# A change to a kernel

A Trainium2 kernel in raw Bass. Each change is traced through the code before it is run; then its result is given, and at the end why.

## The inputs

From the reference program:

~~~python
D_MODEL = 1024
BATCH = 1
SEQ = 1024
DEPTH = 1
DEC_BATCH = 8
DEC_SEQ = 1
PAST_LEN = 1024
PAGE_SIZE = 128
A_HEADS = 4
A_DK = 128
A_DV = 128
A_WIDTH = A_HEADS * A_DK
A_CHUNK = 64
B_WIDTH = 512
B_BLOCKS = 8
B_BW = B_WIDTH // B_BLOCKS
CONV_W = 4
LRU_C = 8.0
C_HEADS = 8
C_KV_HEADS = 2
C_GROUP = C_HEADS // C_KV_HEADS
C_DH = 64
C_WIDTH = C_HEADS * C_DH
CMP_LEN = 32
CMP_STRIDE = 16
SLC_BLK = 64
SLC_TOPN = 16
WINDOW = 512
Q_BLK = 128
SLC_QBLK = 32
ROPE_THETA = 10000.0
ATT_SCALE = C_DH ** -0.5
N_BRANCH = 3
BR_WIDTH = 512
C_KV_COLS = 6 * C_KV_HEADS * C_DH
IN_SIZES = (A_WIDTH, A_WIDTH, A_WIDTH, A_WIDTH, B_WIDTH, B_WIDTH, C_WIDTH, C_KV_COLS, 3 * C_HEADS, C_WIDTH, N_BRANCH * D_MODEL)
N_IN = sum(IN_SIZES)
ALPHA = (2 * DEPTH) ** 0.25
BETA = (8 * DEPTH) ** -0.25
LN_EPS = 1e-5
NEG_INF = -1e30
FORCED_SCORE = 1e9
kernel_name = 'hybrid_hgrn2_rglru_nsa_decoder_step'
~~~

The reference program's inputs, by name, type and shape:

~~~text
x_prompt: float32 [1, 1024, 1024]
x_sample: float32 [8, 1, 1024]
c_prompt: float32 [1, 1024]
c_sample: float32 [8, 1024]
cache_nsa_kv: float32 [1, 80, 128, 4, 2, 64]
page_table: int32 [8, 8]
state_win_kv: float32 [1, 8, 512, 2, 2, 64]
state_hgrn: float32 [1, 8, 4, 128, 128]
state_rglru: float32 [1, 8, 512]
state_conv: float32 [1, 8, 3, 512]
ada_w: float32 [1, 1024, 3072]
ada_b: float32 [1, 3072]
w_in: float32 [1, 1024, 7960]
a_lb: float32 [1, 512]
a_norm_g: float32 [1, 512]
b_conv_w: float32 [1, 4, 512]
b_conv_b: float32 [1, 512]
b_gate_a_w: float32 [1, 8, 64, 64]
b_gate_a_b: float32 [1, 512]
b_gate_x_w: float32 [1, 8, 64, 64]
b_gate_x_b: float32 [1, 512]
b_lambda: float32 [1, 512]
c_cmp_pos: float32 [1, 2, 32, 64]
c_cmp_w1: float32 [1, 2, 2048, 64]
c_cmp_w2: float32 [1, 2, 64, 64]
w_branch: float32 [1, 3, 512, 1024]
w_out: float32 [1, 1024, 1024]
ln_g: float32 [1, 1024]
ln_b: float32 [1, 1024]
~~~

## The kernel

This version passes the check below. Parts that the changes do not touch are left out, as marked.

~~~python
import concourse.bass as bass
from concourse import mybir
F32 = mybir.dt.float32
F32R = mybir.dt.float32r
BF16 = mybir.dt.bfloat16
I32 = mybir.dt.int32
ALU = mybir.AluOpType
ACT = mybir.ActivationFunctionType
AX = mybir.AxisListType.X
MUL, ADD, SUB, MAX, MIN = ALU.mult, ALU.add, ALU.subtract, ALU.max, ALU.min
P = 128
D = 1024
KT = D // P
NS = 8
T = 1024
NT = T // P
TC = NS + T
CH = TC // 3
W = 512
HD = 64
NCMP = 63
C0 = 4 * W + 2 * W
CKV = C0 + W
CCG = CKV + 768
CCZ = CCG + 24
CMG = CCZ + W
ALPHA = 2.0 ** 0.25
EPS = 1e-5
SCALE = HD ** -0.5
NEG = -1e30
LRU_C = 8.0
LEVELS = [64, 32, 16, 8, 4, 2, 1]
ND = 6
XR = 128 * 2
BASE = 16512
END = (229368 - BASE) // 4
O_H = 0
O_G = O_H + 2 * KT * TC
O_CS = O_G + 1272
O_RAW = O_CS + 2328
O_W = O_RAW + 3 * 1024
O_F = O_W + 8192
# ... lines 43 to 60 left out
    def rope(pos):
        ang = (pos.astype(np.float32)[:, None] * inv[None, :]).astype(np.float32)
        c, s = np.cos(ang), np.sin(ang)
        return np.concatenate([c, c, s, -s], 1).astype(np.float32)
# ... lines 65 to 82 left out
class Ring:
    def __init__(self, nc, ctx, name, slots):
        self.full = ctx.enter_context(nc.semaphore(name + "_full"))
        self.free = ctx.enter_context(nc.semaphore(name + "_free"))
        self.p, self.c = 0, 0
        self.p0, self.c0 = 0, 0
        self.pslots = self.cslots = slots
    def restart_filling(self, slots):
        self.p0, self.pslots = self.p, slots
    def restart_emptying(self, slots):
        self.c0, self.cslots = self.c, slots
    def acquire(self, eng):
        if self.p - self.p0 >= self.pslots:
            eng.wait_ge(self.free, self.p - self.pslots + 1)
        self.p += 1
        return (self.p - self.p0 - 1) % self.pslots
    def take(self, eng):
        self.c += 1
        eng.wait_ge(self.full, self.c)
        return (self.c - self.c0 - 1) % self.cslots
class Steps:
    def __init__(self, eng, own):
        self.eng, self.own, self.n = eng, own, {}
    def fire(self, ins, sem):
        ins.then_inc(sem, 1)
        self.n[sem.name] = self.n.get(sem.name, 0) + 1
        return self.n[sem.name]
    def mark(self, sem):
        self.eng.sem_inc(sem, 1)
        self.n[sem.name] = self.n.get(sem.name, 0) + 1
    def __call__(self, ins, sem=None):
        sem = sem or self.own
        self.eng.wait_ge(sem, self.fire(ins, sem))
# ... lines 116 to 131 left out
UNITS = w_units()
U_CZ, U_A, U_B, U_M, U_O = 6, 8, 16, 20, 44
def attention_units():
    u = []
    for t in range(NT):
        u.append((0, t, 0, 0, 0, 4))
        for k in (1, 2):
            for hh in range(4):
                for g in range(2):
                    n = t + 1 if k == 1 else min(t + 1, 5)
                    u.append((k, t, hh, g, t + 1 - n, n))
    return u
AU = attention_units()
def score_banks(u):
    return [u % 4] if AU[u][1] < 4 else [2 * (u % 2), 2 * (u % 2) + 1]
def scores_before(u):
    users = [w for w in range(max(0, u - 4), u) if set(score_banks(w)) & set(score_banks(u))]
    return users[-1] if users else None
def scores_due(u):
    def ahead(w):
        return min(w + 2, len(AU) - 1) if w + 2 < len(AU) and AU[w + 2][1] < 4 else min(w + 1, len(AU) - 1)
    first = ahead(u - 1) + 1 if u else 1
    return range(first, ahead(u) + 1)
def layer_program(nc, ctx, a, o):
    def sb(name, off, shape, dt=F32, parts=P):
        n = 1
        for x in shape:
            n *= x
        size = n * (2 if dt == BF16 else 4)
        assert 4 * off + size <= 4 * END, (name, off, size)
        t = nc.alloc_sbuf_tensor_at(name, [parts] + list(shape), dt, offset=BASE + 4 * off)
        return t[tuple([slice(None)] * (len(shape) + 1))]
    def sem(name):
        return ctx.enter_context(nc.semaphore(name))
    ps = ctx.enter_context(nc.psum_tensor("ps", [P, 8, 512], F32))
    H = [sb("h_hi", O_H, [KT, TC], F32R), sb("h_lo", O_H + KT * TC, [KT, TC], F32R)]
    Hf = [x.bitcast(F32) for x in H]
    G = sb("const_g", O_G, [GN])
    ID = G[:, 0:128]
    o_ = O_G + GN
    MOD = sb("mod", o_, [24, 9]); o_ += 216
    PRM = sb("prm", o_, [60]); o_ += 64
    CST = sb("cst", o_, [4, 32]); o_ += 128
    G3 = sb("g3", o_, [NT, 24]); o_ += 192
    SM = sb("sm", o_, [2, 24]); o_ += 48
    NM = sb("nm", o_, [8]); o_ += 8
    CW = sb("cw", o_, [24]); o_ += 24
    PB = sb("posbias", o_, [2]); o_ += 8
    C8 = sb("c8", o_, [8]); o_ += 8
    LN = sb("ln", o_, [32]); o_ += 32
    KP = sb("pages", o_, [64], I32); o_ += 64
    POST = sb("post", o_, [64]); o_ += 64
    assert o_ <= O_CS, o_
    CS = sb("cs", O_CS, [1816], parts=NS)
    CSR = sb("csr", O_CS + 1816, [512], parts=NS)
    RAW = sb("w_raw", O_RAW, [3, 4, 256])
    WS = [[sb("w%d_%s" % (i, x), O_W + 4096 * i + 2048 * j, [8, 256], F32R) for j, x in enumerate(("hi", "lo"))]
          for i in range(2)]
    WX = [[sb("w%d_%s" % (i, x), O_F + 12384 + 4096 * (i - 2) + 2048 * j, [8, 256], F32R)
           for j, x in enumerate(("hi", "lo"))] for i in (2, 3)]
    def wslot(u):
        if u < U_O:
            return WS[u % 2]
        return (WS + WX)[u - U_O]
    XIN = sb("xin", O_F, [NT, D])
    ADW = sb("adw", O_F + 8192, [4, 8, 256])
    ADG = sb("adg", O_F, [4, 8, 256])
    HRAW = sb("hraw", O_F + 16384, [2, T])
    o_ = O_F + 18432
    XS = sb("xs", o_, [D], parts=NS)
    C9 = sb("c9", o_ + 1024, [D], parts=9)
    PRMR = sb("prmr", o_ + 2048, [P], parts=60)
    CSTR = sb("cstr", o_ + 2176, [W], parts=32)
    CT = sb("ct", O_F + 20224 + 1536, [8, 9])
    HRS = sb("hrs", o_ + 2760, [8, 8])
    POSR = sb("posr", o_ + 2832, [2, HD], parts=64)
    KV = sb("kv", O_F, [NT, 768])
    KTT = sb("kt", O_F + 6144, [4, T])
    QRT = sb("qrt", O_F + 10240, [4, T])
    CC = sb("const_c", O_F + 14336, [1792])
    QT = sb("qt", O_F + 16128, [4, T])
    o_ = O_F + 20224
    QTOK = sb("qtok", o_, [512])
    QRTOK = sb("qrtok", o_ + 512, [512])
    RTA = sb("rta", o_ + 1024, [256])
    RTB = sb("rtb", o_ + 1280, [256])
    HKV = sb("hkv", o_, [2, P])
    KCB = sb("kcb", o_ + 256, [P])
    PBA = sb("pba", o_ + 960, [2, P])
    CGT = sb("cgt", O_F + 5 * 768, [TC], parts=24)
    VCB = sb("vcb", o_ + 384, [P])
    W2B = sb("w2b", o_ + 512, [2, P])
    W1B = sb("w1b", O_W, [2, 32, P])
    PR = sb("pr", O_W, [3, 1024])
    PT = sb("pt", O_W + 3072, [2, 1024])
    SC = sb("sc", O_W + 5120, [512])
    TO = sb("to", O_W + 5632, [2, 512])
    W1S = sb("w1s", O_W + 6144, [2, 16, HD])
    o_ = O_F
    PG = sb("pg", o_, [2, 8, 256]); o_ += 4096
    PGC = sb("pgc", o_, [2, 4, 512]); o_ += 4096
    WR = sb("wr", o_, [2, 4, 256]); o_ += 2048
    CMT = sb("cmt", o_, [2, 2, 512]); o_ += 2048
    KST = sb("kst", o_, [T]); o_ += 1024
    KWT = sb("kwt", o_, [512]); o_ += 512
    O_SRW = o_
    SRW = sb("srw", o_, [1040], parts=8); o_ += 1040
# ... lines 239 to 241 left out
    HKS = sb("hks", o_, [2, 2 * NCMP], parts=64); o_ += 256
    KCS = sb("kcs", o_, [64]); o_ += 64
    VCS = sb("vcs", o_, [P], parts=64); o_ += 128
    PCS = sb("pcs", o_, [72], parts=8); o_ += 72
    SEL = sb("sel", o_, [112], parts=8); o_ += 112
    QBD = sb("qbd", o_, [2, 64]); o_ += 128
    NKT = sb("nkt", o_, [8]); o_ += 8
    PTS = sb("pts", o_, [112]); o_ += 112
    OTS = sb("ots", o_, [3, 64]); o_ += 192
# ... lines 251 to 254 left out
    NVR = sb("nvr", o_, [2, P], parts=1); o_ += 256
    assert o_ <= O_F + 16128
    EXQ = sb("exq", O_SRW, [512], parts=64)
    QROW = sb("qrow", O_SRW + 512, [2, P], parts=64)
    YF = sb("yf", O_F, [4, TC])
    SGZ = sb("sgz", O_F + 4128, [2, 512])
    YTK = sb("ytk", O_F + 5152, [2, 512])
    o_ = O_F + 6176
    CGX = sb("cgx", o_, [24], parts=64)
    GX = sb("gx", o_ + 24, [3], parts=64)
    CZX = sb("czx", o_ + 32, [512], parts=64)
    CZ1 = sb("cz1", o_ + 544, [64], parts=64)
    CZ2 = sb("cz2", o_ + 608, [64], parts=64)
    OSB = sb("osb", o_ + 672, [3, 64], parts=64)
    YSM = sb("ysm", o_ + 864, [512], parts=64)
    o_ = O_F
    LM = sb("lm", o_, [8, P], BF16); o_ += 512
    RM = sb("rm", o_, [T], BF16); o_ += 512
    ONES = sb("ones", o_, [P]); o_ += 128
    AS = []
# ... lines 275 to 279 left out
    XQ = sb("xq", o_, [2, 9, XR]); o_ += 2 * 9 * XR
    DD = sb("dd", o_, [ND, XR]); o_ += ND * XR
    EL = sb("el", o_, [2, 2]); o_ += 8
    SGA = sb("sga", o_, [TC]); o_ += TC
    MSK = sb("msk", o_, [8, P]); o_ += 1024
    STA = sb("sta", o_, [P]); o_ += 128
    KOT = sb("kot", o_, [2, P]); o_ += 256
    YA = sb("ya", o_, [TC]); o_ += TC
    assert o_ <= END, o_ - END
    CA = sb("const_a", O_F + 1152 + 5280, [2176])
    STS = sb("sts", O_CS, [NS, P])
    OT = sb("ot", O_CS + 1024, [TC])
    ATT = sb("att", O_CS + 2056, [2, P])
    YH = [sb("y_hi", O_F, [4, TC], F32R), sb("y_lo", O_F + 4 * TC, [4, TC], F32R)]
    o_ = O_F + 8 * TC
    BXP = sb("bxp", o_, [2, 8 + 3 + T]); o_ += 2 * 1040
    BZ = sb("bz", o_, [2, TC]); o_ += 2 * TC
    BU = sb("bu", o_, [2, TC]); o_ += 2 * TC
    BR = sb("br", o_, [TC]); o_ += TC
    BI = sb("bi", o_, [TC]); o_ += TC
    BA = sb("ba", o_, [TC]); o_ += TC
    BT = sb("bt", o_, [TC]); o_ += TC
    BHS = sb("bhs", o_, [TC]); o_ += TC
    GWB = sb("gwb", o_, [2, 2, P]); o_ += 512
    OCO = sb("oco", o_, [2, 32]); o_ += 64
    OCR = sb("ocr", o_, [4, P], parts=32); o_ += 512
    assert o_ <= END, o_ - END
    ACC = sb("acc", O_F + 8 * TC, [8, TC])
    o_ = O_F + 16 * TC
    SGM = sb("sgm", O_CS, [2, TC])
    TMM = sb("tmm", o_, [CH]); o_ += CH
    YST = sb("yst", o_, [TC * 2]); o_ += 2 * TC
    assert o_ <= END, o_ - END
    GB = sb("gb", O_CS, [D])
    GSR = sb("gsr", O_CS + 1024, [D], parts=9)
    XRL = sb("xrl", O_F, [3, D])
    RR = sb("rr", O_F + 3072, [2, D])
    YY = sb("yy", O_F + 5120, [2, D])
    LNG = sb("lng", O_F + 7168, [D])
    LNB = sb("lnb", O_F + 8192, [D])
    BST = sb("bst", O_F + 9216, [2, 6])
    BAG = sb("bag", O_F + 9232, [4])
    scratch = [nc.dram_tensor("y_spill%d" % n, [P, 4, TC], F32, kind="Internal").ap() for n in range(2)]
    win = a["w_in"][0]
    const_g, const_c, const_a = a["const_g"], a["const_c"], a["const_a"]
    ld = {n: sem("ld_" + n) for n in ("g", "x", "cc", "w1", "lng", "sts", "yst")}
    adw_in = [sem("adw_in%d" % i) for i in range(4)]
    w1_first, w1_before = adw_in[3], 48
    raw_in = [sem("raw_in%d" % i) for i in range(3)]
    gw_in = [sem("gw_in%d" % i) for i in range(2)]
# ... lines 330 to 336 left out
    kv_out = []
    def ring(name, slots):
        return Ring(nc, ctx, name, slots)
    ev = {}
    def e(name):
        if name not in ev:
            ev[name] = sem(name)
        return ev[name]
    halves_before = [0]
    for u in UNITS:
        halves_before.append(halves_before[-1] + u[2])
    act3 = ring("xt", 6)
    hraw_ring = ring("hraw", 2)
    p1 = ring("p1", 4)
    tq = ring("tq", 2)
    tr = ring("tr", 2)
    ta = ring("ta", 1)
    tv = ring("tv", 1)
    sa = ring("sa", 2)
    sv = ring("sv", 1)
    pz = ring("pz", 4)
    tz = ring("tz", 2)
    pq = ring("pq", 2)
    pf = ring("pf", 2)
    y_sent = [sem("y_sent%d" % i) for i in range(2)]
    yp = o["y_prompt"][0].rearrange("(t p) d -> p t d", p=P)
    def y_out(sp, t):
        sp.wait_ge(e("y_ready"), t + 1)
        if t:
            sp.dma_start(yp[:, t - 1], YY[:, t % 2]).then_inc(y_sent[t % 2], 16)
        else:
            sp.dma_start(o["y_sample"].rearrange("b t d -> (b t) d"), YY[0:8, 0]).then_inc(y_sent[0], 16)
    def yc_transposes(pe, t):
        pe.wait_ge(e("yc_tok"), t)
        b = tz.acquire(pe)
        for i in range(4):
            last = nc.tensor.transpose(ps[:, 4 + b, P * i:P * i + P], YTK[:, (t - 1) % 2, P * i:P * i + P], ID)
        last.then_inc(tz.full, 1)
    def yc_out(act, st, t):
        q = tz.take(act)
        st(nc.scalar.activation(YF[:, :, NS + P * (t - 1):NS + P * t], ps[:, 4 + q, :].rearrange("p (c t) -> p c t", c=4), ACT.Copy), tz.free)
    def a_items(h):
        plan = "F P0 P1 R0 P2 R1 P3 P4 R2 P5 R3 P6 P7 R4 P8 S R5 P9 R6 P10 R7 N P11".split()
        return [(x[0], int(x[1:] or 0)) for x in plan if (x[0] == "P" and h < 4) or (x[0] != "P" and h > 0)]
    block = ctx.enter_context(nc.Block())
    @block.sync
    def _(sp):
        total = [0]
        def out_dma(dst, src):
            sp.dma_start(dst, src).then_inc(outs, 16)
            total[0] += 16
# ... lines 388 to 401 left out
        adv = a["ada_w"][0].rearrange("(k p) n -> p k n", p=P)
        xv = a["x_prompt"][0].rearrange("(t p) d -> p t d", p=P)
        for i in range(8):
            if i >= 4:
                sp.wait_ge(e("ada_used"), i - 3)
            sp.dma_start(ADW[:, i % 4], adv[:, :, 256 * i:256 * i + 256]).then_inc(adw_in[i % 4], 16)
            sp.dma_start(XIN[:, i], xv[:, i]).then_inc(ld["x"], 16)
        half = [0]
        def load_half(u, hf):
            name, runs, nh = UNITS[u]
            n = half[0]
            half[0] += 1
            if n >= 3:
                sp.wait_ge(half_split, n - 2)
            c = 0
            for col, w in runs:
                if name.startswith("br"):
                    src = a["w_branch"][0, int(name[2])].rearrange("(k p) n -> p k n", p=P)[:, :, col:col + w]
                elif name == "out":
                    src = a["w_out"][0].rearrange("(k p) n -> p k n", p=P)[:, 4 * hf:4 * hf + 4, col:col + w]
                else:
                    src = win.rearrange("(k p) n -> p k n", p=P)[:, 4 * hf:4 * hf + 4, col:col + w]
                sp.dma_start(RAW[:, n % 3, :, c:c + w], src).then_inc(raw_in[n % 3], 16)
                c += w
        def load_unit(u):
            for hf in range(UNITS[u][2]):
                load_half(u, hf)
        load_unit(0)
        load_unit(1)
        sp.wait_ge(act3.full, 16)
        for i in range(4):
            sp.dma_start(ADG[:, i], adv[:, :, 2 * D + 256 * i:2 * D + 256 * i + 256]).then_inc(adw_in[i], 16)
        sp.wait_ge(e("h_ready"), 1)
        sp.dma_start(CC, const_c).then_inc(ld["cc"], 16)
        for u in range(2, 6):
            load_unit(u)
        def load_w1(c, sem_):
            for h in range(2):
                hp = slice(64 * h, 64 * h + 64)
                sp.dma_start(W1B[hp, c, :, hp], a["c_cmp_w1"][0, c].rearrange("(j d) o -> d j o", d=HD)).then_inc(sem_, 16)
# ... lines 442 to 470 left out
            def page(j):
                i = sp.value_load(KP[0:1, 8 * b + j:8 * b + j + 1], min_val=0, max_val=npool - 1)
                return cache[bass.ds(i, 1)]
# ... lines 474 to 505 left out
        def head_out(h):
            sp.wait_ge(e("ya_done"), h + 1)
            sp.dma_start(scratch[1][:, h], YA).then_inc(spilled, 16)
            out_dma(o["hgrn_sample"][0, :, h].rearrange("b k v -> k b v"), STS)
            out_dma(o["hgrn_prompt"][0, 0, h], STA)
            sp.wait_ge(outs, total[0])
            sp.wait_ge(spilled, 16 * (h + 2))
            sp.sem_inc(e("a_free"), 1)
            if h < 3:
                sp.dma_start(STS, a["state_hgrn"][0, :, h + 1].rearrange("b k v -> k b v")).then_inc(ld["sts"], 16)
# ... lines 516 to 546 left out
        for m in range(3):
            def y_in(hf):
                n = 2 * (m - 1) + hf
                if n:
                    sp.wait_ge(e("yst_used"), n)
                else:
                    sp.wait_ge(outs, total[0])
                sp.dma_start(YST, scratch[2 - m][:, 2 * hf:2 * hf + 2].rearrange("p c t -> p (c t)")).then_inc(ld["yst"], 16)
            for i in range(8):
                if m and i == 0:
                    y_in(0)
                if m or i > 1:
                    load_unit(U_M + 8 * m + i)
                if m and i == 0:
                    y_in(1)
        load_unit(U_O)
        sp.wait_ge(e("acc_split"), 1)
        for t in (LNG, a["ln_g"]), (LNB, a["ln_b"]):
            sp.dma_start(t[0], t[1][0:1].to_broadcast([P, D])).then_inc(ld["lng"], 16)
        for u in range(U_O + 1, U_O + 4):
            load_unit(u)
        for t in range(9):
            if t >= 3:
                sp.wait_ge(e("x_used"), t - 2)
            if t:
                sp.dma_start(XRL[:, t % 3], xv[:, t - 1]).then_inc(adw_in[t % 3], 16)
            else:
                sp.dma_start(XRL[0:8, 0], a["x_sample"].rearrange("b t d -> (b t) d")).then_inc(adw_in[0], 16)
            if t >= 2:
                y_out(sp, t - 2)
# ... lines 577 to 582 left out
    def _(pool):
        st = Steps(pool, own["pool"])
        n = [0]
        arrived = [0, 0, 0]
        def split_unit(u):
            for hf in range(UNITS[u][2]):
                split_half(u, hf)
# ... lines 590 to 627 left out
        def differences(h, q):
            S = AS[h % 2]
# ... lines 630 to 669 left out
    def _(pe):
        mm = nc.tensor.matmul
        def split_product(out, wt, ht, ks, wcols, hcols, w_is_lhs):
            last = None
            n = len(ks)
            for i, k in enumerate(ks):
                for j, (x, y) in enumerate(((0, 0), (0, 1), (1, 0))):
                    wa, ha = wt[x][:, k, wcols], ht[y][:, k, hcols]
                    l, r = (wa, ha) if w_is_lhs else (ha, wa)
                    last = mm(out, lhsT=l, rhs=r, start=(i == 0 and j == 0), stop=(i == n - 1 and j == 2))
            return last
        def weights(u):
            pe.wait_ge(half_split, halves_before[u + 1])
        def drain(*rings):
            for r in rings:
                if r.p:
                    pe.wait_ge(r.free, r.p)
        pe.wait_ge(ld["g"], (2 + 1 + 7 + 2 + 2) * 16)
        nc.tensor.transpose(ps[:, 7, 0:60], PRMR, ID[0:60, 0:60])
        for j in range(4):
            nc.tensor.transpose(ps[:, 7, 64 + 32 * j:96 + 32 * j], CSTR[:, P * j:P * j + P], ID[0:32, 0:32])
        for k in range(8):
            last = nc.tensor.transpose(ps[:, 7, 192 + 9 * k:201 + 9 * k], C9[:, P * k:P * k + P], ID[0:9, 0:9])
        last = nc.tensor.transpose(ps[:, 7, 448:512], POSR.rearrange("p h d -> p (h d)"), ID[0:64, 0:64])
        last.then_inc(e("cols_psum"), 1)
        pe.wait_ge(e("ct_ready"), 1)
        def modulation(i):
            pe.wait_ge(adw_in[i % 4], 16 * (i // 4 + 1))
            for j in (2 * i, 2 * i + 1):
                for k in range(8):
                    last = mm(ps[:, 6, 9 * j:9 * j + 9], lhsT=ADW[:, i % 4, k, P * (j % 2):P * (j % 2) + P],
                              rhs=CT[:, k, :], start=(k == 0), stop=(k == 7))
            last.then_inc(e("ada_used"), 1)
        for i in range(8):
            modulation(i)
        pe.wait_ge(ld["x"], 9 * 16)
        for d in range(8):
            dc = slice(P * d, P * d + P)
            last = nc.tensor.transpose(ps[:, 7, 320 + 8 * d:328 + 8 * d], XS[:, dc], ID[0:8, 0:8])
        last.then_inc(e("cols_psum"), 1)
        for d in range(8):
            dc = slice(P * d, P * d + P)
            for hf in range(2):
                b = act3.acquire(pe)
                for t in range(4):
                    last = nc.tensor.transpose(ps[:, b, P * t:P * t + P], XIN[:, 4 * hf + t, dc], ID)
                last.then_inc(act3.full, 1)
        drain(act3)
        pe.wait_ge(e("h_ready"), 1)
        def tok_cols(t):
            return slice(0, P) if t == 0 else slice(NS + P * (t - 1), NS + P * t)
        def transpose_q(t):
            pe.wait_ge(e("q_tok"), t)
            b = tq.acquire(pe)
            for i in range(4):
                last = nc.tensor.transpose(ps[:, 4 + b, P * i:P * i + P], QTOK[:, P * i:P * i + P], ID)
            last.then_inc(tq.full, 1)
            pe.wait_ge(e("q_roped"), t)
            b = tr.acquire(pe)
            for i in range(4):
                last = nc.tensor.transpose(ps[:, 6 + b, P * i:P * i + P], QRTOK[:, P * i:P * i + P], ID)
            last.then_inc(tr.full, 1)
        weights(1)
        for t in range(9):
            b = p1.acquire(pe)
            for half in range(2):
                last = split_product(ps[:, b, 256 * half:256 * half + 256], wslot(half), H, range(8),
                                     slice(0, 256), tok_cols(t), False)
            last.then_inc(p1.full, 1)
            if t >= 2:
                transpose_q(t - 1)
        pe.wait_ge(p1.full, 9)
        pe.sem_inc(w_used, 2)
        transpose_q(8)
        def transpose_k(u, t):
            if u == 3:
                pe.wait_ge(e("kv_tok"), t)
                b = tq.acquire(pe)
                for i in range(2):
                    last = nc.tensor.transpose(ps[:, 4 + b, P * i:P * i + P], KV[:, t - 1, P * i:P * i + P], ID)
                last.then_inc(tq.full, 1)
            else:
                c = 256 if u == 4 else 512
                pe.wait_ge(e("k_roped"), 8 * (u - 4) + t)
                b = tr.acquire(pe)
                nc.tensor.transpose(ps[:, 6 + b, 0:P], KV[:, t - 1, c:c + P], ID).then_inc(tr.full, 1)
        b = p1.acquire(pe)
        for j in range(8):
            if j % 2 == 0:
                pe.wait_ge(adw_in[j // 2], 48)
            for k in range(8):
                last = mm(ps[:, b, 9 * j:9 * j + 9], lhsT=ADG[:, j // 2, k, P * (j % 2):P * (j % 2) + P],
                          rhs=CT[:, k, :], start=(k == 0), stop=(k == 7))
        last.then_inc(p1.full, 1)
        weights(2)
        for c in range(3):
            b = p1.acquire(pe)
            last = split_product(ps[:, b, 0:CH], wslot(2), H, range(8), slice(0, P), slice(CH * c, CH * c + CH), True)
            last.then_inc(p1.full, 1)
        pe.wait_ge(p1.full, p1.p)
        pe.sem_inc(w_used, 1)
        pe.wait_ge(p1.free, p1.p)
        b = p1.acquire(pe)
        for t in range(9):
            c0, n = (0, NS) if t == 0 else (NS + P * (t - 1), P)
            last = nc.tensor.transpose(ps[0:n, b, 24 * t:24 * t + 24], CGT[:, c0:c0 + n], ID[0:24, 0:24])
        last.then_inc(p1.full, 1)
        for u in range(3, 6):
            weights(u)
            for t in range(9):
                b = p1.acquire(pe)
                last = split_product(ps[:, b, 0:256], wslot(u), H, range(8), slice(0, 256), tok_cols(t), False)
                last.then_inc(p1.full, 1)
                if t >= 2:
                    transpose_k(u, t - 1)
            pe.wait_ge(p1.full, p1.p)
            pe.sem_inc(w_used, 1)
            transpose_k(u, 8)
# ... lines 788 to 828 left out
        def transposes(u):
            k, t, hh, g, k0, n = AU[u]
            pe.wait_ge(e("p_exp"), u + 1)
            for c in range(0, n, 4):
                rg = ta if c == 0 else tv
                rg.acquire(pe)
                bank = 4 if c == 0 else 5
                for i in range(min(4, n - c)):
                    last = nc.tensor.transpose(ps[:, bank, P * i:P * i + P], PR[:, u % 3, P * (c + i):P * (c + i) + P], ID)
                last.then_inc(rg.full, 1)
            need.append((ta.p, tv.p))
# ... lines 840 to 859 left out
        NU = len(AU)
# ... lines 861 to 872 left out
        for x in range(2):
            nc.tensor.transpose(ps[:, 2, 64 * x:64 * x + 64], QROW[:, x, :], ID[0:64, 0:64])
        nc.tensor.transpose(ps[:, 2, 128:136], CS[:, 768:896], ID[0:8, 0:8]).then_inc(e("q_cols"), 1)
        pe.wait_ge(e("q_bd"), 1)
        def page_transposes(b, groups):
# ... lines 878 to 890 left out
        def hidden(b):
            pe.wait_ge(sa.free, 4 * b + 2)
            pe.wait_ge(sv.free, 3 * b + 2)
            if b:
                pe.wait_ge(e("s_gelu"), b)
            for c in range(2):
                for j in range(16):
                    last = mm(ps[0:64, 3, 128 * c:128 * c + 2 * NCMP], lhsT=W1S[:, c, j, :],
                              rhs=CMT[:, c, :, j:j + 8 * (NCMP - 1) + 1:8], start=(j == 0), stop=(j == 15))
            last.then_inc(e("s_hid"), 1)
# ... lines 901 to 904 left out
        for b in range(NS):
# ... lines 906 to 938 left out
            for i in range(3):
                nc.tensor.transpose(ps[:, 7, 484 + 8 * i:492 + 8 * i], PW8[:, P * i:P * i + P], ID[0:8, 0:8])
            nc.tensor.transpose(ps[:, 6, 0:8], PW8[:, 384:512], ID[0:8, 0:8]).then_inc(e("s_pt"), 1)
            pe.wait_ge(e("s_pts"), b + 1)
            mm(ps[:, 6, 8:16], lhsT=VCS[0:NCMP, :], rhs=PTS[0:NCMP, 0:8], start=True, stop=True)
# ... lines 944 to 974 left out
        def feature_group(rg, bank0, wt, wcols):
            for c in range(3):
                b = rg.acquire(pe)
                last = split_product(ps[:, bank0 + b, 0:CH], wt, H, range(8), wcols, slice(CH * c, CH * c + CH), True)
                last.then_inc(rg.full, 1)
# ... lines 980 to 1000 left out
        def a_levels(h, c):
            S = AS[h % 2]
# ... lines 1003 to 1014 left out
            if i >= 1:
                pe.wait_ge(e("kot_ready"), i)
            nc.tensor.transpose(ps[:, 2, 0:P], XQ[:, q % 2, 8, cc], ID).then_inc(e("kot_full"), 1)
        def a_output(h, c):
            S = AS[h % 2]
# ... lines 1020 to 1032 left out
        def a_sample(h):
            S = AS[h % 2]
# ... lines 1035 to 1046 left out
        def a_norm(h):
            for c in range(3):
                b = pf.acquire(pe)
                if c == 0:
                    pe.wait_ge(e("sq_ready"), h + 1)
                mm(ps[:, 3 + b, 0:CH], lhsT=ONES, rhs=YA[:, CH * c:CH * c + CH], start=True, stop=True).then_inc(pf.full, 1)
# ... lines 1053 to 1076 left out
        def columns_out(j):
            pe.wait_ge(e("oc_cols"), j + 1)
            nc.tensor.transpose(ps[0:20, 6, P * j:P * j + P], OCO[:, j % 2, 0:20], ID).then_inc(e("oc_rows"), 1)
        for j in range(5):
            if j < 4:
# ... lines 1082 to 1092 left out
            if j < 4:
                feature_group(act3, 0, wslot(U_B + j), slice(P, 2 * P))
                pe.wait_ge(act3.full, act3.p)
                pe.sem_inc(w_used, 1)
            if j >= 2:
# ... lines 1098 to 1101 left out
        for m in range(3):
            for dp in range(4):
                u = U_M + 8 * m + 2 * dp
                weights(u)
                for i in range(2):
                    feature_group(act3, 0, wslot(u), slice(P * i, P * i + P))
                    if i == 0:
                        continue
                    pe.wait_ge(act3.full, act3.p)
                    pe.sem_inc(w_used, 1)
                    weights(u + 1)
# ... lines 1113 to 1116 left out
                    for x in range(2):
                        for c in range(3):
                            b = tv.acquire(pe)
                            last = split_product(ps[:, 4 + b, 0:CH], wslot(u + 1), YH, range(4), slice(P * x, P * x + P),
                                                 slice(CH * c, CH * c + CH), True)
# ... lines 1122 to 1124 left out
                if dp == 3:
                    pe.sem_inc(e("y_used"), 1)
        drain(act3, tv)
        tv.restart_filling(4)
        for j in range(8):
            last = nc.tensor.transpose(ps[0:9, 6 + j // 4, P * (j % 4):P * (j % 4) + P], MOD[:, 16 + j, :], ID)
        last.then_inc(e("gate_psum"), 1)
        pe.wait_ge(e("gate_sbuf"), 1)
        for q in range(2):
            last = mm(ps[:, 4 + q, :], lhsT=ID[0:9, 8:9].to_broadcast([9, P]), rhs=GSR[:, 512 * q:512 * q + 512], start=True, stop=True)
        last.then_inc(e("gate_psum"), 1)
        pe.wait_ge(e("gate_sbuf"), 2)
        pe.wait_ge(e("acc_split"), 1)
        for t in range(9):
            for q in range(4):
                if t == 0:
                    weights(U_O + q)
                if q % 2 == 0:
                    b = tv.acquire(pe)
                last = split_product(ps[:, b, 256 * (q % 2):256 * (q % 2) + 256], wslot(U_O + q), H, range(8), slice(0, 256), tok_cols(t), False)
                if q % 2:
                    last.then_inc(tv.full, 1)
    @block.scalar
    def _(act):
        st = Steps(act, own["act"])
        A = nc.scalar.activation
        CP = ACT.Copy
# ... lines 1152 to 1162 left out
        for t in range(9):
# ... lines 1164 to 1166 left out
            else:
                if t == 1:
                    act.wait_ge(e("h_ready"), 1)
                if t >= 2:
                    act.wait_ge(e("q_roped"), t - 1)
# ... lines 1172 to 1174 left out
                st(A(dst, src, CP), e("q_tok"))
                st.mark(p1.free)
            if t >= 2:
                q = tq.take(act)
                st(A(QT[:, :, P * (t - 2):P * (t - 1)], ps[:, 4 + q, :].rearrange("p (h c) -> p h c", h=4), CP), tq.free)
        q = tq.take(act)
        st(A(QT[:, :, P * 7:P * 8], ps[:, 4 + q, :].rearrange("p (h c) -> p h c", h=4), CP), tq.free)
        def k_out(t):
            q = tq.take(act)
            st(A(KTT[:, 0:2, P * (t - 1):P * t], ps[:, 4 + q, 0:256].rearrange("p (h c) -> p h c", h=2), CP), tq.free)
        b = p1.take(act)
        for j in range(8):
            st(A(MOD[:, 16 + j, :], ps[:, b, 9 * j:9 * j + 9], ACT.Identity, bias=PRM[:, 16 + j:17 + j]), p1.free if j == 7 else None)
        for c in range(3):
            b = p1.take(act)
            st(A(CGT[:, CH * c:CH * c + CH], ps[0:24, b, 0:CH], CP), p1.free)
        b = p1.take(act)
        st(A(CS[:, 1280:1304], ps[0:8, b, 0:24], CP))
        st(A(G3, ps[:, b, 24:216].rearrange("p (t c) -> p t c", t=8), ACT.Sigmoid), p1.free)
        for u in range(3, 6):
            c = (u - 3) * 256
# ... lines 1196 to 1213 left out
        def exps(u):
            k, t, hh, g, k0, n = AU[u]
            act.wait_ge(e("nm_ready"), u + 1)
            if u >= 3:
                act.wait_ge(e("pv_done"), u - 2)
            if k == 0:
                st(A(PR[:, u % 3, 0:512], SC, ACT.Exp, scale=SCALE), e("p_exp"))
            else:
                s = score_banks(u)[0]
                src = ps[:, s:s + 2, :].rearrange("p b c -> p (b c)")[:, 0:P * n]
                st(A(PR[:, u % 3, 0:P * n], src, ACT.Exp, bias=NM[:, u % 4:u % 4 + 1], scale=SCALE,
                     accum_out=SM[:, t % 2, 8 * k + 2 * hh + g:8 * k + 2 * hh + g + 1]), e("p_exp"))
        def ta_out(u):
            n = min(4, AU[u][5])
            ta.take(act)
            if u >= 2:
                act.wait_ge(e("pv_done"), u - 1)
            st(A(PT[:, u % 2, 0:P * n], ps[:, 4, 0:P * n], CP), ta.free)
# ... lines 1232 to 1238 left out
        def keys_out(b, i):
            if b and i == 0:
                act.wait_ge(e("s_hid"), b)
            if b and i == 2:
                act.wait_ge(e("s_scored"), b)
            q = sa.take(act)
            st(A(dsts[i], ps[:, q, :], CP), sa.free)
# ... lines 1246 to 1278 left out
        def a_group(h, i):
            S = AS[h % 2]
# ... lines 1281 to 1306 left out
        def a_exps(h, q):
            S = AS[h % 2]
# ... lines 1309 to 1320 left out
        def a_key(i):
            act.wait_ge(e("kot_full"), i + 1)
            if i >= 2:
                act.wait_ge(e("chunk_full"), i - 1)
            st(A(KOT[:, i % 2], ps[:, 2, 0:P], CP), e("kot_ready"))
        def a_norm(h):
            act.wait_ge(e("ot_ready"), h + 1)
            if h:
                act.wait_ge(e("a_free"), h)
            st(A(YA, OT, ACT.Square), e("sq_ready"))
            for c in range(3):
                b = pf.take(act)
                st(A(YA[:, CH * c:CH * c + CH], ps[:, 3 + b, 0:CH], ACT.Ln, bias=G[:, GEPS:GEPS + 1], scale=1.0 / P), pf.free)
            st(A(YA, YA, ACT.Exp, scale=-0.5), e("rms_ready"))
# ... lines 1335 to 1402 left out
    def _(v):
        st = Steps(v, own["dve"])
        V = nc.vector
        tt, ts, stt, cp = V.tensor_tensor, V.tensor_scalar, V.scalar_tensor_tensor, V.tensor_copy
        def bc(x, shape):
            return x.to_broadcast(shape)
        v.wait_ge(e("cols_psum"), 1)
        st(cp(PRM, ps[:, 7, 0:60]))
        st(cp(POST, ps[:, 7, 448:512]))
        st(cp(CST, ps[:, 7, 64:192].rearrange("p (j c) -> p j c", j=4)))
        st(cp(CT, ps[:, 7, 192:264].rearrange("p (k c) -> p k c", k=8)), e("ct_ready"))
        v.wait_ge(e("lam_ln"), 1)
        st(ts(LN[:, 20:24], PRM[:, 56:60], -1.0, 0.0, MUL, MAX))
        st(tt(LN[:, 20:24], LN[:, 20:24], LN[:, 16:20], ADD))
        st(V.tensor_scalar_mul(C8[:, 0:4], LN[:, 20:24], -LRU_C))
        st(V.tensor_scalar_mul(C8[:, 4:8], LN[:, 20:24], LRU_C), e("prm8_ready"))
        v.wait_ge(e("ada_used"), 8)
        st(tt(MOD[:, 0:16, :], ps[:, 6, 0:144].rearrange("p (j c) -> p j c", c=9), bc(PRM[:, 0:16].unsqueeze(2), [P, 16, 9]), ADD))
        st(V.tensor_scalar_add(MOD[:, 8:16, :], MOD[:, 8:16, :], 1.0), e("mod_ready"))
        v.wait_ge(e("cols_psum"), 2)
        st(tt(HRS, ps[:, 7, 320:384].rearrange("p (d b) -> p d b", d=8), MOD[:, 8:16, 0:8], MUL))
        st(tt(HRS, HRS, MOD[:, 0:8, 0:8], ADD))
        st(cp(H[0][:, :, 0:8], HRS))
        st(tt(H[1][:, :, 0:8], HRS, Hf[0][:, :, 0:8], SUB))
        for d in range(8):
            s = hraw_ring.take(v)
            st(cp(H[0][:, d, NS:TC], HRAW[:, s, :]))
            st(tt(H[1][:, d, NS:TC], HRAW[:, s, :], Hf[0][:, d, NS:TC], SUB), hraw_ring.free)
        st.mark(e("h_ready"))
        def rope(dst, src, tab, n, sem_, parts=P):
            x = src.rearrange("p (h d) -> p h d", d=HD)
            y = dst.rearrange("p (h d) -> p h d", d=HD)
            ta_ = RTA[0:parts, 0:64 * n].rearrange("p (h d) -> p h d", d=HD)
            tb_ = RTB[0:parts, 0:64 * n].rearrange("p (h d) -> p h d", d=HD)
            tab = tab.unsqueeze(1)
            st(tt(ta_, x, bc(tab[:, :, 0:64], [parts, n, 64]), MUL))
            st(tt(tb_, x, bc(tab[:, :, 64:128], [parts, n, 64]), MUL))
            st(tt(y[:, :, 0:32], ta_[:, :, 0:32], tb_[:, :, 32:64], ADD))
            st(tt(y[:, :, 32:64], ta_[:, :, 32:64], tb_[:, :, 0:32], ADD), sem_)
        def qr_out(t):
            q = tr.take(v)
            st(cp(QRT[:, :, P * (t - 1):P * t], ps[:, 6 + q, :].rearrange("p (h c) -> p h c", h=4)), tr.free)
        v.wait_ge(ld["cc"], 16)
        for t in range(1, 9):
# ... lines 1447 to 1449 left out
            tab = CC[:, P * (t - 1):P * t]
            rope(QRTOK[:, 0:256], QTOK[:, 0:256], tab, 4, None)
            rope(QRTOK[:, 256:512], QTOK[:, 256:512], tab, 4, e("q_roped"))
            if t >= 2:
                qr_out(t - 1)
        qr_out(8)
        for u in (4, 5):
            c = 256 * (u - 3)
            def kr_out(t):
                q = tr.take(v)
                st(cp(KTT[:, u - 2, P * (t - 1):P * t], ps[:, 6 + q, 0:P]), tr.free)
            for t in range(1, 9):
                v.wait_ge(e("kv_tok"), 8 * (u - 3) + t)
                rope(KV[:, t - 1, c:c + P], KV[:, t - 1, c:c + P], CC[:, P * (t - 1):P * t], 2, e("k_roped"))
                if t >= 2:
                    kr_out(t - 1)
            kr_out(8)
        tab = G[0:8, GRP:GRP + 128]
        rope(CSR[:, 0:256], CS[:, 0:256], tab, 4, None, 8)
        rope(CSR[:, 256:512], CS[:, 256:512], tab, 4, None, 8)
        rope(CS[:, 768:896], CS[:, 768:896], tab, 2, None, 8)
        rope(CS[:, 1024:1152], CS[:, 1024:1152], tab, 2, e("cs_roped"), 8)
        st.mark(e("kv_done"))
# ... lines 1473 to 1490 left out
        NU = len(AU)
# ... lines 1492 to 1511 left out
        def tv_out(u):
            n = AU[u][5]
            if n > 4:
                tv.take(v)
                if u >= 2:
                    v.wait_ge(e("pv_done"), u - 1)
                st(cp(PT[:, u % 2, 512:P * n], ps[:, 5, 0:P * (n - 4)]), tv.free)
            if AU[u][0] == 0:
                t = AU[u][1]
                v.wait_ge(e("p_exp"), u + 1)
                st(V.reduce_sum(SM[:, t % 2, 0:8], PR[:, u % 3, 0:512].rearrange("p (h c) -> p h c", c=64), AX))
# ... lines 1523 to 1568 left out
        def keys_out(b, i):
            if b and i == 0:
                v.wait_ge(e("s_hid"), b)
            if b and i == 2:
                v.wait_ge(e("s_scored"), b)
            q = sv.take(v)
            st(cp(dsts[i], ps[:, 2 + q, :]), sv.free)
# ... lines 1576 to 1662 left out
        def a_group(h, i):
            S = AS[h % 2]
            c = i % 3
            cc = slice(CH * c, CH * c + CH)
            if i < 3 or i >= 9:
                n = 6 * h + (i if i < 3 else i - 6)
                v.wait_ge(e("sg_ready"), n + 1)
                st(tt(S["q" if i < 3 else "z"][:, cc], SGA[:, cc], ps[:, n % 2, 0:CH], MUL), pq.free)
            if i == 5:
                v.wait_ge(e("sp_ready"), h + 1)
                st(stt(S["b"], in0=S["b"], scalar=0.0, in1=SGA, op0=MIN, op1=SUB), e("a_lf"))
                st(V.tensor_tensor_scan(S["b"][:, NS:TC], RM, S["b"][:, NS:TC], 0.0, MUL, ADD), e("a_scan"))
        def a_factors(h, q):
            S = AS[h % 2]
# ... lines 1677 to 1690 left out
                    def r4(y):
                        return y.rearrange("p (n two m) -> p n two m", two=2, m=m)
# ... lines 1693 to 1700 left out
        def a_att(h, c):
            natt[0] += 1
            i = 8 * h + c
            v.wait_ge(e("att_full"), natt[0])
            st(tt(MSK, ps[:, 5:7, :].rearrange("p b (l t) -> p (b l) t", t=P), LM, MUL), e("att_masked"))
            if i >= 2:
                v.wait_ge(e("chunk_full"), i - 1)
            st(V.reduce_sum(ATT[:, i % 2], MSK.rearrange("p l t -> p t l"), AX), e("att_ready"))
        def a_chunk(h, c):
            i = 8 * h + c
            v.wait_ge(e("chunk_full"), i + 1)
            if c == 0 and h:
                v.wait_ge(e("a_free"), h)
            st(cp(OT[:, NS + P * c:NS + P * c + P], ps[:, 7, P:2 * P]))
            if c == 0:
                st(cp(STA, ps[:, 7, 2 * P:3 * P]), e("s_ready"))
            else:
                st(stt(STA, in0=STA, scalar=EL[:, (4 * h + c // 2) % 2, c % 2:c % 2 + 1], in1=ps[:, 7, 2 * P:3 * P], op0=MUL, op1=ADD), e("s_ready"))
        def a_sample(h):
            S = AS[h % 2]
            st(ts(LN[:, 0:8], S["k"][:, 0:8], -1.0, 1.0, MUL, ADD))
            v.wait_ge(ld["sts"], 16 * (h + 1))
            st(tt(STS, STS, bc(LN[:, 0:8].unsqueeze(2), [P, 8, P]), MUL))
            natt[0] += 1
            v.wait_ge(e("att_full"), natt[0])
            st(tt(MSK, ps[:, 5:7, :].rearrange("p b (l t) -> p (b l) t", t=P), bc(S["k"][:, 0:8].unsqueeze(2), [P, 8, P]), MUL), e("att_masked"))
            st(tt(STS, STS, MSK, ADD), e("sts_done"))
            v.wait_ge(e("os_full"), h + 1)
            st(cp(OT[:, 0:8], ps[:, 7, 384:392]), e("os_read"))
        def a_norm(h):
            v.wait_ge(e("sq_ready"), h + 1)
            st(stt(OT, in0=OT, scalar=PRM[:, 24 + h:25 + h], in1=AS[h % 2]["z"], op0=MUL, op1=MUL))
            v.wait_ge(e("rms_ready"), h + 1)
            st(tt(YA, OT, YA, MUL), e("ya_done"))
# ... lines 1735 to 1768 left out
        def b_rows(j):
            v.wait_ge(e("oc_rows"), j + 1)
            st(cp(OCR[0:20, j], ps[0:20, 6, P * j:P * j + P]))
# ... lines 1772 to 1804 left out
        for m in range(3):
# ... lines 1806 to 1815 left out
            for dt in range(8):
                v.wait_ge(e("sgm_ready"), n + 1)
                for c in range(3):
# ... lines 1819 to 1823 left out
                    else:
                        st(tt(TMM, SGM[:, n % 2, cc], src, MUL), tv.free)
                        st(tt(ACC[:, dt, cc], ACC[:, dt, cc], TMM, ADD))
                st.mark(e("sg_used"))
                n += 1
        v.wait_ge(e("y_used"), 3)
        for d in range(8):
            v.wait_ge(e("acc_high"), d + 1)
            st(tt(H[1][:, d], ACC[:, d], Hf[0][:, d], SUB))
        st.mark(e("acc_split"))
        v.wait_ge(e("gate_psum"), 1)
        st(cp(GSR, ps[0:9, 6:8, :].rearrange("p b c -> p (b c)")), e("gate_sbuf"))
        v.wait_ge(e("gate_psum"), 2)
        st(cp(GB, ps[:, 4:6, :].rearrange("p b c -> p (b c)")), e("gate_sbuf"))
        v.wait_ge(ld["lng"], 32)
        tv.restart_emptying(4)
        for t in range(9):
            r = P if t else NS
            gate = GB if t else GSR[0:8]
            rr, yy, xx = RR[0:r, t % 2], YY[0:r, t % 2], XRL[0:r, t % 3]
            for q in range(2):
                b = tv.take(v)
                st(tt(rr[:, 512 * q:512 * q + 512], gate[:, 512 * q:512 * q + 512], ps[0:r, b, :], MUL), tv.free)
            v.wait_ge(adw_in[t % 3], 48 + 16 * (t // 3 + 1))
            st(stt(rr, in0=xx, scalar=ALPHA, in1=rr, op0=MUL, op1=ADD), e("x_used"))
            for q in range(2):
                st(V.bn_stats(BST[0:r, q], rr[:, 512 * q:512 * q + 512]))
# ... lines 1851 to 1860 left out
_INS = ["x_prompt", "x_sample", "c_prompt", "c_sample", "cache_nsa_kv", "page_table", "state_win_kv", "state_hgrn",
# ... lines 1862 to 1864 left out
_OUTS = [("y_prompt", (1, T, D)), ("y_sample", (NS, 1, D)), ("nsa_kv_prompt", (1, 1, T, 4, 2, HD)),
# ... lines 1866 to 1869 left out
def kernel(**inputs):
# ... lines 1871 to 1879 left out
    for n, x in given.items():
        arrays["in_" + n] = x
        ins[n] = nc.dram_tensor("in_" + n, x.shape, mybir.dt.from_np(x.dtype), kind="ExternalInput").ap()
    for n, shape in _OUTS:
        outs[n] = nc.dram_tensor("out_" + n, shape, F32, kind="ExternalOutput").ap()
# ... lines 1885 to 1889 left out
~~~

## The check

Each version is built for the chip and then run in the instruction-level simulator with its race detector on. The run must end, and the outputs must be finite and agree with the reference within bounds. A version can fail by a data race, a semaphore race, a deadlock, NaN or inf, wrong values, a read of memory that it has not written, or a refusal by the build. The simulator fills memory that was never written with NaN and refuses most reads of bytes that still belong to an earlier tile.

## Change 1, to the kernel above

~~~diff
--- before.py
+++ after.py
@@ -202,6 +202,9 @@
     C9 = sb("c9", o_ + 1024, [D], parts=9)
     PRMR = sb("prmr", o_ + 2048, [P], parts=60)
     CSTR = sb("cstr", o_ + 2176, [W], parts=32)
+    MODR = sb("mod_rows", O_F + 16384, [2 * D], parts=9)
+    GROW = sb("gate_rows", O_F + 8192, [D], parts=9)
+    GBI = sb("gate_bias", O_F + 8192 + 1024, [D], parts=9)
     CT = sb("ct", O_F + 20224 + 1536, [8, 9])
     HRS = sb("hrs", o_ + 2760, [8, 8])
     POSR = sb("posr", o_ + 2832, [2, HD], parts=64)
@@ -320,6 +323,7 @@
     BST = sb("bst", O_F + 9216, [2, 6])
     BAG = sb("bag", O_F + 9232, [4])
     scratch = [nc.dram_tensor("y_spill%d" % n, [P, 4, TC], F32, kind="Internal").ap() for n in range(2)]
+    gate_rows = nc.dram_tensor("gate_rows_dram", [9, D], F32, kind="Internal").ap()
     win = a["w_in"][0]
     const_g, const_c, const_a = a["const_g"], a["const_c"], a["const_a"]
     ld = {n: sem("ld_" + n) for n in ("g", "x", "cc", "w1", "lng", "sts", "yst")}
@@ -345,7 +349,7 @@
     halves_before = [0]
     for u in UNITS:
         halves_before.append(halves_before[-1] + u[2])
-    act3 = ring("xt", 6)
+    act3 = ring("xt", 4)
     hraw_ring = ring("hraw", 2)
     p1 = ring("p1", 4)
     tq = ring("tq", 2)
@@ -405,6 +409,9 @@
             if i >= 4:
                 sp.wait_ge(e("ada_used"), i - 3)
             sp.dma_start(ADW[:, i % 4], adv[:, :, 256 * i:256 * i + 256]).then_inc(adw_in[i % 4], 16)
+            if i < 4:
+                sp.dma_start(XIN[:, i], xv[:, i]).then_inc(ld["x"], 16)
+        for i in range(4, 8):
             sp.dma_start(XIN[:, i], xv[:, i]).then_inc(ld["x"], 16)
         half = [0]
         def load_half(u, hf):
@@ -432,8 +439,13 @@
         for i in range(4):
             sp.dma_start(ADG[:, i], adv[:, :, 2 * D + 256 * i:2 * D + 256 * i + 256]).then_inc(adw_in[i], 16)
         sp.wait_ge(e("h_ready"), 1)
+        sp.dma_start(GBI, a["ada_b"][0:1, 2 * D:3 * D].to_broadcast([9, D])).then_inc(adw_in[0], 16)
         sp.dma_start(CC, const_c).then_inc(ld["cc"], 16)
-        for u in range(2, 6):
+        for u in range(2, 4):
+            load_unit(u)
+        sp.wait_ge(e("gate_row"), 1)
+        sp.dma_start(gate_rows, GROW).then_inc(adw_in[0], 16)
+        for u in range(4, 6):
             load_unit(u)
         def load_w1(c, sem_):
             for h in range(2):
@@ -561,6 +573,9 @@
                     y_in(1)
         load_unit(U_O)
         sp.wait_ge(e("acc_split"), 1)
+        sp.wait_ge(adw_in[0], 80)
+        sp.dma_start(GB, gate_rows[8:9].to_broadcast([P, D])).then_inc(ld["lng"], 16)
+        sp.dma_start(GSR, gate_rows).then_inc(ld["lng"], 16)
         for t in (LNG, a["ln_g"]), (LNB, a["ln_b"]):
             sp.dma_start(t[0], t[1][0:1].to_broadcast([P, D])).then_inc(ld["lng"], 16)
         for u in range(U_O + 1, U_O + 4):
@@ -695,13 +710,21 @@
         pe.wait_ge(e("ct_ready"), 1)
         def modulation(i):
             pe.wait_ge(adw_in[i % 4], 16 * (i // 4 + 1))
+            if i >= 2:
+                pe.wait_ge(e("mod_row"), i - 1)
+            for k in range(8):
+                last = mm(ps[0:9, 4 + i % 2, 0:256], lhsT=CT[:, k, :], rhs=ADW[:, i % 4, k, :], start=(k == 0), stop=(k == 7))
+            last.then_inc(e("ada_used"), 1)
+        def modulation_columns(i):
+            pe.wait_ge(e("mod_row"), i + 1)
             for j in (2 * i, 2 * i + 1):
-                for k in range(8):
-                    last = mm(ps[:, 6, 9 * j:9 * j + 9], lhsT=ADW[:, i % 4, k, P * (j % 2):P * (j % 2) + P],
-                              rhs=CT[:, k, :], start=(k == 0), stop=(k == 7))
-            last.then_inc(e("ada_used"), 1)
+                last = nc.tensor.transpose(ps[:, 6, 9 * j:9 * j + 9], MODR[:, P * j:P * j + P], ID[0:9, 0:9])
+            last.then_inc(e("cols_psum"), 1)
         for i in range(8):
             modulation(i)
+            if i:
+                modulation_columns(i - 1)
+        modulation_columns(7)
         pe.wait_ge(ld["x"], 9 * 16)
         for d in range(8):
             dc = slice(P * d, P * d + P)
@@ -753,14 +776,13 @@
                 pe.wait_ge(e("k_roped"), 8 * (u - 4) + t)
                 b = tr.acquire(pe)
                 nc.tensor.transpose(ps[:, 6 + b, 0:P], KV[:, t - 1, c:c + P], ID).then_inc(tr.full, 1)
-        b = p1.acquire(pe)
-        for j in range(8):
-            if j % 2 == 0:
-                pe.wait_ge(adw_in[j // 2], 48)
-            for k in range(8):
-                last = mm(ps[:, b, 9 * j:9 * j + 9], lhsT=ADG[:, j // 2, k, P * (j % 2):P * (j % 2) + P],
-                          rhs=CT[:, k, :], start=(k == 0), stop=(k == 7))
-        last.then_inc(p1.full, 1)
+        for j in range(2):
+            b = p1.acquire(pe)
+            for x in range(2):
+                pe.wait_ge(adw_in[2 * j + x], 48)
+                for k in range(8):
+                    last = mm(ps[0:9, b, 256 * x:256 * x + 256], lhsT=CT[:, k, :], rhs=ADG[:, 2 * j + x, k, :], start=(k == 0), stop=(k == 7))
+            last.then_inc(p1.full, 1)
         weights(2)
         for c in range(3):
             b = p1.acquire(pe)
@@ -1126,14 +1148,6 @@
                     pe.sem_inc(e("y_used"), 1)
         drain(act3, tv)
         tv.restart_filling(4)
-        for j in range(8):
-            last = nc.tensor.transpose(ps[0:9, 6 + j // 4, P * (j % 4):P * (j % 4) + P], MOD[:, 16 + j, :], ID)
-        last.then_inc(e("gate_psum"), 1)
-        pe.wait_ge(e("gate_sbuf"), 1)
-        for q in range(2):
-            last = mm(ps[:, 4 + q, :], lhsT=ID[0:9, 8:9].to_broadcast([9, P]), rhs=GSR[:, 512 * q:512 * q + 512], start=True, stop=True)
-        last.then_inc(e("gate_psum"), 1)
-        pe.wait_ge(e("gate_sbuf"), 2)
         pe.wait_ge(e("acc_split"), 1)
         for t in range(9):
             for q in range(4):
@@ -1182,9 +1196,10 @@
         def k_out(t):
             q = tq.take(act)
             st(A(KTT[:, 0:2, P * (t - 1):P * t], ps[:, 4 + q, 0:256].rearrange("p (h c) -> p h c", h=2), CP), tq.free)
-        b = p1.take(act)
-        for j in range(8):
-            st(A(MOD[:, 16 + j, :], ps[:, b, 9 * j:9 * j + 9], ACT.Identity, bias=PRM[:, 16 + j:17 + j]), p1.free if j == 7 else None)
+        act.wait_ge(e("h_ready"), 1)
+        for j in range(2):
+            b = p1.take(act)
+            st(A(GROW[:, 512 * j:512 * j + 512], ps[0:9, b, :], CP), p1.free)
         for c in range(3):
             b = p1.take(act)
             st(A(CGT[:, CH * c:CH * c + CH], ps[0:24, b, 0:CH], CP), p1.free)
@@ -1416,10 +1431,13 @@
         st(tt(LN[:, 20:24], LN[:, 20:24], LN[:, 16:20], ADD))
         st(V.tensor_scalar_mul(C8[:, 0:4], LN[:, 20:24], -LRU_C))
         st(V.tensor_scalar_mul(C8[:, 4:8], LN[:, 20:24], LRU_C), e("prm8_ready"))
-        v.wait_ge(e("ada_used"), 8)
+        for i in range(8):
+            v.wait_ge(e("ada_used"), i + 1)
+            st(cp(MODR[:, 256 * i:256 * i + 256], ps[0:9, 4 + i % 2, 0:256]), e("mod_row"))
+        v.wait_ge(e("cols_psum"), 9)
         st(tt(MOD[:, 0:16, :], ps[:, 6, 0:144].rearrange("p (j c) -> p j c", c=9), bc(PRM[:, 0:16].unsqueeze(2), [P, 16, 9]), ADD))
         st(V.tensor_scalar_add(MOD[:, 8:16, :], MOD[:, 8:16, :], 1.0), e("mod_ready"))
-        v.wait_ge(e("cols_psum"), 2)
+        v.wait_ge(e("cols_psum"), 10)
         st(tt(HRS, ps[:, 7, 320:384].rearrange("p (d b) -> p d b", d=8), MOD[:, 8:16, 0:8], MUL))
         st(tt(HRS, HRS, MOD[:, 0:8, 0:8], ADD))
         st(cp(H[0][:, :, 0:8], HRS))
@@ -1453,6 +1471,10 @@
             if t >= 2:
                 qr_out(t - 1)
         qr_out(8)
+        v.wait_ge(p1.free, 11)
+        v.wait_ge(adw_in[0], 64)
+        st(tt(GROW, GROW, GBI, ADD), e("gate_row"))
+        v.wait_ge(adw_in[0], 80)
         for u in (4, 5):
             c = 256 * (u - 3)
             def kr_out(t):
@@ -1831,11 +1853,7 @@
             v.wait_ge(e("acc_high"), d + 1)
             st(tt(H[1][:, d], ACC[:, d], Hf[0][:, d], SUB))
         st.mark(e("acc_split"))
-        v.wait_ge(e("gate_psum"), 1)
-        st(cp(GSR, ps[0:9, 6:8, :].rearrange("p b c -> p (b c)")), e("gate_sbuf"))
-        v.wait_ge(e("gate_psum"), 2)
-        st(cp(GB, ps[:, 4:6, :].rearrange("p b c -> p (b c)")), e("gate_sbuf"))
-        v.wait_ge(ld["lng"], 32)
+        v.wait_ge(ld["lng"], 64)
         tv.restart_emptying(4)
         for t in range(9):
             r = P if t else NS
@@ -1844,7 +1862,7 @@
             for q in range(2):
                 b = tv.take(v)
                 st(tt(rr[:, 512 * q:512 * q + 512], gate[:, 512 * q:512 * q + 512], ps[0:r, b, :], MUL), tv.free)
-            v.wait_ge(adw_in[t % 3], 48 + 16 * (t // 3 + 1))
+            v.wait_ge(adw_in[t % 3], (80 if t % 3 == 0 else 48) + 16 * (t // 3 + 1))
             st(stt(rr, in0=xx, scalar=ALPHA, in1=rr, op0=MUL, op1=ADD), e("x_used"))
             for q in range(2):
                 st(V.bn_stats(BST[0:r, q], rr[:, 512 * q:512 * q + 512]))
~~~

### Trace

1. Hunks in order.
- New SBUF names: `MODR` at O_F+16384 (2048 words, 9 parts), `GROW` at O_F+8192 and `GBI` at O_F+9216 (1024 words each).
- New DRAM tensor `gate_rows` [9, D].
- `act3` goes from 6 slots to 4.
- SP: `XIN` loads 4..7 move behind the `ADW` loads.
- SP: a `GBI` load (+16 on `adw_in[0]`) after `h_ready`; the `gate_rows` store (+16 on `adw_in[0]`) between units 3 and 4.
- SP tail: wait 80, then `GB` and `GSR` loads on `ld["lng"]`.
- PE: modulation as rows in banks 4/5, then transposes into bank 6 counted on `cols_psum`.
- PE: gate product as rows in two `p1` slots; tail gate work removed.
- ACT: copies the gate rows to `GROW`.
- DVE: eight `MODR` copies (`mod_row`), `cols_psum` waits of 9 and 10, gate bias add, wait 80, `ld["lng"]` wait 64, x wait 80+.

2. Modulation rows. PE i=0 writes bank 4, i=1 bank 5. i=2 waits `mod_row` >= 1, the copy out of bank 4, before rewriting it. i=7 waits 6, the copy of i=5 out of bank 5. DVE copy i waits `ada_used` >= i+1. `modulation_columns(i)` waits `mod_row` >= i+1 and writes bank 6, which DVE reads only at `cols_psum` >= 9 = 1+8. The `XS` transposes make 10. PE and DVE are never in one bank together here. Circular? Copy i needs only matmul i, and matmul i needs only copy i-2, so it closes. SP's `ada_used` >= i-3 still counts one per unit.

3. Shapes and flags. `lhsT=CT[:, k, :]` is 128x9 and `rhs` 128x256, giving 9x256 fp32, half a bank. For the gate, x=1 starts at column 256 of the same bank; its `start` clears the bits of the whole bank, but the x=0 group is finished and its data stays, as the Trainium skill's PSUM page states. The [9,128] transposes against `ID[0:9, 0:9]` give 128x9. All legal.

4. `MODR` overlays exactly `HRAW` (16384..18432). Its last reader is `modulation_columns(7)`, which precedes `cols_psum` 9 and so `mod_ready`. The ACT writer of `HRAW` is left out, so its wait is not visible. `XS` begins at 18432, clear of `MODR`. Nothing printed is in conflict.

5. `act3` with 4 slots: the x transposes now use banks 0..3, away from `MODR` copies in 4/5. Sixteen groups still give `act3.full` 16. Later restarts and takes are partly left out; the printed `feature_group` takes its slot from the ring.

6. `GROW` and `GBI` in `ADW[:, 0]` (8192..10240): PE read that slot for i=4, before `h_ready`; ACT and SP both wait `h_ready`. `QRT` starts at 10240. `KTT[:, 2]` and `KTT[:, 3]` cover 8192..10240, but DVE writes them only in the u=4,5 loop, after `v.wait_ge(adw_in[0], 80)`. `KTT[:, 0:2]` covers 6144..8192, so ACT's `k_out` stays below. No overlap in time.

7. Counts on `adw_in[0]`: ADW 0 gives 16, ADW 4 gives 32, ADG 0 gives 48, GBI 64, the store 80. XRL at t=0 gives 96 = 80+16; t=3 gives 112, t=6 gives 128. The others keep 48+. Every final number agrees.

8. Are those increments ordered against the waits? ADW 4 is issued after `ada_used` 1, so behind PE's wait for 16. ADG 0 is issued after `act3.full` 16, behind PE's wait for 32. The store is issued after `gate_row`, behind DVE's wait for 64. XRL 0 comes behind SP's wait for 80.

9. GBI is the remaining one. SP runs `sp.dma_start(ADG[:, i], ...).then_inc(adw_in[i], 16)`, then `sp.wait_ge(e("h_ready"), 1)`, then `sp.dma_start(GBI, ...).then_inc(adw_in[0], 16)`. Does `h_ready` imply that ADG 0 has landed? `h_ready` is marked by DVE after eight `hraw_ring` slots, which come from `XIN` and `MOD`. Nothing in that chain waits for an ADG load. PE's first wait on it, `pe.wait_ge(adw_in[2 * j + x], 48)` with j=0, x=0, comes after the nine `p1` tiles, far behind `h_ready`. So ADG 0 and GBI may be in flight together on one semaphore standing at 32.

10. Does one issuing queue order them? The Trainium skill's DMA page says completion is not FIFO per issuing engine, and that two DMAs in flight sharing one semaphore let a wait pass before the earlier one has fully landed. Here 32 plus 16 partial completions from ADG 0 and GBI together reach 48. Taken alone, that count would let PE read `ADG[:, 0]` while its bytes still hold `XIN` or have partly landed.

11. Could something else protect PE? PE passes `weights(1)` and the nine tiles first; neither waits on an `adw_in` semaphore. `weights(2)` follows the gate product. DVE's wait for 64 is a full total and orders its own bias add, but not PE. The passing code's reuse of `adw_in[3]` for w1 follows units whose splitting needs `w_used`, incremented behind PE's 48 waits, so that count resolves. GBI has no such gate. Timing would usually let ADG 0 land early, but SP does not wait for it before it issues GBI. The question of step 9 stays open and becomes the finding.

12. Gate row hand-over: the q phase uses nine `p1` slots and the gate two, so `p1.free` 11 covers both `GROW` copies; the t=0 lines are left out, but one free per tile fits the ring. SP's store waits for units 2 and 3 only; their splitting needs `w_used` 2, given before the gate product. DVE held at 80 stalls no PE work that unit 3 needs, as its transposes go through `tq` to ACT. No cycle.

13. Tail. `GB` (O_CS..+1024) and `GSR` (+1024..2048) replace `SGM`, which DVE has finished reading by `acc_split`; SP waits for that. `gate_rows` is read after 80. Four loads make `ld["lng"]` 64, waited as a total. The removed `gate_sbuf` waits belonged to the gate copies out of banks 4..7; PE has drained `act3` and `tv` and waits `acc_split`, and no gate copy reads those banks now. `MOD[:, 16:24]` has no printed reader left.

14. Weighing: layout, PSUM, counts and arithmetic hold on the printed lines. The one doubt is PE's wait for 48 on `adw_in[0]`, the semaphore to which both ADG 0 and GBI add. Fault or not depends on no unseen line, because SP's issue lines and PE's wait are printed. If that wait can pass early, a data race on `ADG[:, 0]` is its consequence, but the semaphore is the first thing a detector meets. The forecast is a semaphore race; a pass remains possible if the detector looks only at the order in which the loads happened to finish.

Verdict before the run: it fails with a semaphore race (chance of passing: 27 in 100).

### Result

The version passed the check. It also gave the right result on a Trainium2 chip.

## Why change 1 passed

A near version read memory that it had not written, or went out of bounds:

~~~text
RuntimeError: Attempt to read data for sbuf tensor gate_bias_85 (id: 42) accessed memory that's potentially conflicting with
  - qt_93 (line 162, 
~~~

From that version to this one:

~~~diff
--- before.py
+++ after.py
@@ -204,6 +204,6 @@
     CSTR = sb("cstr", o_ + 2176, [W], parts=32)
     MODR = sb("mod_rows", O_F + 16384, [2 * D], parts=9)
-    GROW = sb("gate_rows", O_F + 16384, [D], parts=9)
-    GBI = sb("gate_bias", O_F + 16384 + 1024, [D], parts=9)
+    GROW = sb("gate_rows", O_F + 8192, [D], parts=9)
+    GBI = sb("gate_bias", O_F + 8192 + 1024, [D], parts=9)
     CT = sb("ct", O_F + 20224 + 1536, [8, 9])
     HRS = sb("hrs", o_ + 2760, [8, 8])
@@ -442,8 +442,10 @@
         sp.dma_start(GBI, a["ada_b"][0:1, 2 * D:3 * D].to_broadcast([9, D])).then_inc(adw_in[0], 16)
         sp.dma_start(CC, const_c).then_inc(ld["cc"], 16)
-        for u in range(2, 6):
+        for u in range(2, 4):
             load_unit(u)
         sp.wait_ge(e("gate_row"), 1)
         sp.dma_start(gate_rows, GROW).then_inc(adw_in[0], 16)
+        for u in range(4, 6):
+            load_unit(u)
         def load_w1(c, sem_):
             for h in range(2):
@@ -1470,4 +1472,8 @@
                 qr_out(t - 1)
         qr_out(8)
+        v.wait_ge(p1.free, 11)
+        v.wait_ge(adw_in[0], 64)
+        st(tt(GROW, GROW, GBI, ADD), e("gate_row"))
+        v.wait_ge(adw_in[0], 80)
         for u in (4, 5):
             c = 256 * (u - 3)
@@ -1481,7 +1487,4 @@
                     kr_out(t - 1)
             kr_out(8)
-        v.wait_ge(p1.free, 11)
-        v.wait_ge(adw_in[0], 64)
-        st(tt(GROW, GROW, GBI, ADD), e("gate_row"))
         tab = G[0:8, GRP:GRP + 128]
         rope(CSR[:, 0:256], CS[:, 0:256], tab, 4, None, 8)
~~~

The easiest place to break is where `GROW` and `GBI` live, words 8192 to 10240 from `O_F`. Their bytes are those of `KTT[:, 2]` and `KTT[:, 3]`. DVE writes these only in `for u in (4, 5)`, and the line before it is `v.wait_ge(adw_in[0], 80)`. 80 is the full total at that point, so the `GBI` load and the `gate_rows` store have both landed. Before that, the same bytes are `ADW[:, 0]`, last read for i=4. SP and ACT both wait for `h_ready` before writing. ACT's `k_out` writes only 6144 to 8192.

The near version put `GBI` at 17408 to 18432 and `GROW` at 16384 to 17408. `QT` covers 16128 to 20224, and ACT fills it during the q phase, after `h_ready`. The message names the pair: a read of `gate_bias` that conflicts with `qt`. `MODR` may use 16384 to 18432, because it is finished before `mod_ready`, ahead of any `QT` copy.

The printed code decides the case, and the message confirms it: overlaid buffers need disjoint lifetimes. Moving the two buffers ended the overlap with `QT`. Moving the bias add and adding the wait for 80 ahead of the `KTT` writes made the new place safe. The `gate_rows` store also moved ahead of the loads of units 4 and 5, so DVE's wait for 80 does not depend on those loads.

The trace in hindsight. Steps 9 to 11 became the forecast. They took `pe.wait_ge(adw_in[2 * j + x], 48)` for a wait that either the `ADG` 0 or the `GBI` load may help to meet, and assumed in step 14 that the detector would report it. The check reported nothing.

The Trainium skill's DMA page still says that completion is not FIFO per issuing engine and that two DMAs in flight on one semaphore can fill each other's count. `h_ready` does not show that `ADG` 0 has landed, but before this wait PE also waits for `q_roped`, which follows DVE's `v.wait_ge(ld["cc"], 16)`, and SP issues the `CC` load behind `ADG` 0. The one correct chip run by itself would not exclude it. In this version's favour is also time: `GBI` is issued after `h_ready`, and PE computes nine `p1` tiles before the wait.

Step 6 did visit the real risk and closed it with the right line. Step 4 checked `MODR` only against `HRAW` and `XS` and left out `QT`, which also covers it; the `h_ready` order closes that.

To carry over. When a change places a new buffer over old ones, list every buffer whose range covers it, and find the wait that ends each lifetime before the next begins. Keep a semaphore hazard that a skill page states apart from a forecast of what the simulator's race detector reports.
